# A change to a kernel

A Trainium2 kernel in raw Bass. Each change is traced through the code before it is run; then its result is given, and at the end why.

## The inputs

From the reference program:

~~~python
D_MODEL = 1024
BATCH = 1
SEQ = 512
DEPTH = 2
DEC_BATCH = 1
DEC_SEQ = 32
PAST_LEN = 512
CHUNK = 64
N_RET_HEADS = 4
RET_DK = 128
RET_DV = 256
RET_ROPE_THETA = 10000.0
N_DIFF_HEADS = 8
DIFF_HD = 64
DIFF_ROT = DIFF_HD // 4
ROPE_THETA = 500000.0
Q_BLOCK = 128
D_FF = 2816
CONV_W = 3
EPS = 1e-6
RET_QK = N_RET_HEADS * RET_DK
RET_V = N_RET_HEADS * RET_DV
DIFF_W = N_DIFF_HEADS * 2 * DIFF_HD
SPLITS = (RET_QK, RET_QK, RET_V, RET_V, DIFF_W, DIFF_W, DIFF_W, D_MODEL, D_MODEL)
IN_W = sum(SPLITS)
kernel_name = 'hybrid_retention_diffattn_streaming_step'
_drawn_inputs = setup_inputs
def setup_inputs(seed: int = 0) -> dict:
    key = jax.random.key(seed)
    ks = jax.random.split(key, 24)
    def nrm(k, shape, scale):
        return jax.random.normal(k, shape, jnp.float32) * scale
    return {
        'x_prompt': nrm(ks[0], (BATCH, SEQ, D_MODEL), 1.0),
        'x_sample': nrm(ks[1], (DEC_BATCH, DEC_SEQ, D_MODEL), 1.0),
        'cache_k': nrm(ks[2], (DEPTH, DEC_BATCH, PAST_LEN, N_DIFF_HEADS, 2 * DIFF_HD), 1.0),
        'cache_v': nrm(ks[3], (DEPTH, DEC_BATCH, PAST_LEN, N_DIFF_HEADS, 2 * DIFF_HD), 1.0),
        'state_ret': nrm(ks[4], (DEPTH, DEC_BATCH, N_RET_HEADS, RET_DK, RET_DV), 0.5),
        'state_conv': nrm(ks[5], (DEPTH, DEC_BATCH, CONV_W - 1, 2 * D_FF), 1.0),
        'norm1_g': 1.0 + nrm(ks[6], (DEPTH, D_MODEL), 0.05),
        'w_in': nrm(ks[7], (DEPTH, D_MODEL, IN_W), D_MODEL ** -0.5),
        'ret_norm_g': 1.0 + nrm(ks[8], (DEPTH, RET_DV), 0.05),
        'q_norm_g': 1.0 + nrm(ks[9], (DEPTH, DIFF_HD), 0.05),
        'k_norm_g': 1.0 + nrm(ks[10], (DEPTH, DIFF_HD), 0.05),
        'lambda_q1': nrm(ks[11], (DEPTH, DIFF_HD), 0.1),
        'lambda_k1': nrm(ks[12], (DEPTH, DIFF_HD), 0.1),
        'lambda_q2': nrm(ks[13], (DEPTH, DIFF_HD), 0.1),
        'lambda_k2': nrm(ks[14], (DEPTH, DIFF_HD), 0.1),
        'diff_norm_g': 1.0 + nrm(ks[15], (DEPTH, 2 * DIFF_HD), 0.05),
        'w_branch_a': nrm(ks[16], (DEPTH, RET_V, D_MODEL), RET_V ** -0.5),
        'w_branch_b': nrm(ks[17], (DEPTH, DIFF_W, D_MODEL), DIFF_W ** -0.5),
        'w_out': nrm(ks[18], (DEPTH, D_MODEL, D_MODEL), D_MODEL ** -0.5),
        'norm2_g': 1.0 + nrm(ks[19], (DEPTH, D_MODEL), 0.05),
        'w_up': nrm(ks[20], (DEPTH, D_MODEL, 2 * D_FF), D_MODEL ** -0.5),
        'conv_w': nrm(ks[21], (DEPTH, CONV_W, 2 * D_FF), CONV_W ** -0.5),
        'conv_b': nrm(ks[22], (DEPTH, 2 * D_FF), 0.02),
        'w_down': nrm(ks[23], (DEPTH, D_FF, D_MODEL), D_FF ** -0.5),
    }
def setup_inputs(seed=0):
    import zlib
    import numpy as np
    out = dict(_drawn_inputs(seed))
    spreads = {}
    factors = {'conv_b': 2.787}
    for name, (base, spread) in spreads.items():
        noise = np.random.default_rng([zlib.crc32(name.encode()), seed]).standard_normal(out[name].shape)
        drawn = base * np.exp(spread * noise) if base else spread * noise
        out[name] = __import__('jax').numpy.asarray(drawn.astype(out[name].dtype))
    for name, factor in factors.items():
        out[name] = (out[name] * factor).astype(out[name].dtype)
    return out
~~~

## The kernel

This version passes the check below. Parts that the changes do not touch are left out, as marked.

~~~python
from contextlib import ExitStack, contextmanager
import numpy as np
import concourse.bass as bass
from concourse import mybir
F32 = mybir.dt.float32
F32R = mybir.dt.float32r
ALU = mybir.AluOpType
ACT = mybir.ActivationFunctionType
AX = mybir.AxisListType.X
ds = bass.ds
P = 128
DEPTH = 2
D_MODEL = 1024
# ... lines 14 to 18 left out
NT = SEQ // P
TILES = NT + 1
ROWS = [P] * NT + [DEC]
RET_HEADS, RET_DK, RET_DV = 4, 128, 256
DIFF_HEADS, DIFF_HD, DIFF_ROT = 8, 64, 16
HW = 2 * DIFF_HD
CHUNK = 64
D_FF = 2816
# ... lines 27 to 33 left out
FB = FT // 2
# ... lines 35 to 54 left out
    decay = np.where(rel[:, None, :] >= 0, np.exp(log_g[None, :, None] * np.maximum(rel, 0)[:, None, :]), 0) * ks
# ... lines 56 to 62 left out
        np.eye(P, dtype=f), rc.reshape(P, -1), rs.reshape(P, -1), dc.reshape(P, -1), dsn.reshape(P, -1),
# ... lines 64 to 81 left out
class Stream:
# ... lines 83 to 90 left out
    def layers(self):
# ... lines 92 to 95 left out
        self.layer, self.phase, self.index, self.here, self.waited = None, "end", None, {}, {}
# ... lines 97 to 117 left out
    def at(self, sem, key=None, k=None):
        if k is None:
            k = self.known.keys[(self.phase, sem, key)] if self.known else 1
        k = max(k, self.waited.get(sem, k))
        if sem in self.pending and k > self.waited[sem]:
            self.settle()
        self.waited[sem] = k
        self.pending.add(sem)
        if self.known is None:
            return self.handles(sem), 1
        c = self.known
        if self.phase == "P":
            return self.handles(sem), k
        value = c.per.get("P", {}).get(sem, 0) + k
        if self.phase == "end":
            return self.handles(sem), value + DEPTH * c.layer(sem)
        value += c.start(self.phase).get(sem, 0)
        if c.layer(sem):
            value = self.layer * c.layer(sem) + value
        each = c.per.get(self.phase, {}).get(sem, 0)
        if self.index is not None and each:
            value = self.index * each + value
        return self.handles(sem), value
    def own(self):
        sem, k = self.last or (self.step, self.here.get(self.step, 0))
        return self.at(sem, k=k)
    def up(self, sem, key=None, n=1):
        self.pending.clear()
        self.here[sem] = self.here.get(sem, 0) + n
        if key is not None:
            assert (self.phase, sem, key) not in self.seen.keys, (self.phase, sem, key)
            self.seen.keys[(self.phase, sem, key)] = self.here[sem]
        if n == 1:
            self.last = (sem, self.here[sem])
        return self.handles(sem), n
    def note(self, sem, key):
        self.seen.keys[(self.phase, sem, key)] = self.here[sem]
    def settle(self):
        self.e.sem_inc(self.handles("settled"), 1)
        self.pending.clear()
# ... lines 158 to 160 left out
def program(nc, A, known):
# ... lines 162 to 164 left out
    with ctx:
# ... lines 166 to 179 left out
        at = 0
# ... lines 181 to 205 left out
        odif = sb("odif", [P, TILES, D_MODEL])
# ... lines 207 to 210 left out
        with ExitStack() as s:
# ... lines 212 to 217 left out
            aT = sb("aT", [P, 2, SEQ], F32, s)
# ... lines 219 to 226 left out
            rinv = sb("rinv", [P, 4, 3], F32, s)
# ... lines 228 to 231 left out
                decay = sb("decay", [P, 2, SEQ], F32, s2)
# ... lines 233 to 254 left out
            up = sb("up", [P, 2, 2, GP + 2], F32, s)
# ... lines 256 to 264 left out
        def pv(bank, rows, n, off=0):
            return ps[0:rows, BANK[bank] + off:BANK[bank] + off + n]
# ... lines 267 to 269 left out
        def units(phase, l, i):
            if phase == "D":
                return [cols("w_in", l, i * UC + COL[n]) for n in ("qd", "kd", "vd", "ga")]
            if phase == "R":
                out = []
                for hh in range(2):
                    q = [(0, P, W["w_in"][ds(l, 1), :, ds(i * 2 * P + hh * P + COL["qr"], P)]),
                         (P, P, W["w_in"][ds(l, 1), :, ds(i * 2 * P + hh * P + COL["kr"], P)])]
# ... lines 278 to 283 left out
            if phase == "F":
                out = []
                for j in range(FB):
                    out.append([(0, P, W["w_up"][ds(l, 1), :, ds(i * FB * P + j * P, P)]),
                                (P, P, W["w_up"][ds(l, 1), :, ds(i * FB * P + j * P + D_FF, P)])])
                for hf in range(2):
                    k0 = 0
                    for nk in DOWN[hf]:
                        out.append((nk, W["w_down"][ds(l, 1), ds(i * FB * P + k0 * P, nk * P), hf * 512:hf * 512 + 512]))
# ... lines 293 to 300 left out
        def cache_load(S, e, l, i, hh):
            for buf, name in ((kc_n, "cache_k"), (vc_n, "cache_v")):
                src = A[name][ds(l, 1), 0, :, ds(i * 2 + hh, 1), :]
                e.dma_start(buf[:, :, :], src.rearrange("a (c p) h d -> p (a c h) d", p=P)).then_inc(*S.up(f"cache{hh}", "kv" if name == "cache_v" else None, n=16))
        def kv_store(S, e, l, i, name, buf):
            dst = A[f"new_{name}_prompt"][ds(l, 1), 0, :, ds(i * 2, 2), :].rearrange("a (c p) h d -> p (a c) h d", p=P)
            e.dma_start(dst, buf[:, 0:NT, :].rearrange("p c (h d) -> p c h d", h=2)).then_inc(*S.up("kv_out", (name, 0), n=16))
            dst = A[f"new_{name}_sample"][ds(l, 1), 0, :, ds(i * 2, 2), :].rearrange("a s h d -> s a h d")
            e.dma_start(dst, buf[0:DEC, NT:TILES, :].rearrange("p c (h d) -> p c h d", h=2)).then_inc(*S.up("kv_out", (name, 4), n=16))
        def sync_program(S):
# ... lines 311 to 347 left out
            with S.layers() as l:
                for phase, _ in ORDER:
                    with S.body(phase) as i:
                        us = units(phase, l, i)
                        assert len(us) == UNITS[phase]
                        if phase == "D":
                            for j, what in enumerate(us):
                                load_unit(j, what)
                                if j == 1:
                                    e.wait_ge(*S.at("o_ready", k=0))
                                    e.wait_ge(*S.at("t_ready", k=0))
                                    e.wait_ge(*S.at("pool_step", k=0))
                                    cache_load(S, e, l, i, 0)
# ... lines 361 to 367 stand in the diff
                                    e.wait_ge(*S.at("act_free_t", k=0))
                                    e.wait_ge(*S.at("dve_free_t", k=0))
# ... lines 370 to 376 stand in the diff
                                             .rearrange("a h d e -> d (a h e)")).then_inc(*S.up("sin_in", ("s", hh), n=16))
                        else:
                            for j, what in enumerate(us):
                                load_unit(j, what)
            e.wait_ge(*S.at("w_ready", k=-2))
# ... lines 382 to 385 left out
            for m in range(TILES):
                dst = A["y_prompt"][0, m * P:(m + 1) * P, :] if m < NT else A["y_sample"][0]
                e.dma_start(dst, x[0:ROWS[m], m, :]).then_inc(*S.up("y_out", "y%d" % m, n=16))
# ... lines 389 to 436 left out
        def pe_program(S):
            e = S.e
            free = {}
            def acquire(bank, act=0, dve=0):
                if bank not in free:
                    free[bank] = {"act": 0, "dve": 0, "last": ("act", "dve")}
                b = free[bank]
                for who in b["last"]:
                    e.wait_ge(*S.at(f"{who}_free_{bank}", k=b[who]))
                b["last"] = tuple(w for w, n in (("act", act), ("dve", dve)) if n)
                b["act"] += act
                b["dve"] += dve
# ... lines 449 to 458 left out
            def t_tile(j, col, half, X, act=0, dve=0, bank=None):
                bank = bank or mm_bank()
                acquire(bank, act, dve)
# ... lines 462 to 504 left out
            def norm(key):
                for c in range(KC):
                    if c == 0:
                        e.wait_ge(*S.at("dve_step", ("xn", key)))
                    feature_transposes(lambda m: xn[0:ROWS[m], m, c * P:(c + 1) * P], f"s{c % 2}", ("norm", c), 1, 1)
            S.prime("mm_ready", 1)
            S.prime("pe_step", 1)
            S.prime("o_ready", 1)
# ... lines 513 to 524 left out
            with S.layers():
                with S.body("N"):
                    start()
                    acquire("s0b")
                    acquire("s1b")
                    norm("n")
                with S.body("D"):
# ... lines 532 to 535 left out
                    def cached_keys(hh):
                        e.wait_ge(*S.at(f"cache{hh}", "kv"))
                        acquire("t", act=1)
# ... lines 539 to 542 left out
                    def queries(m):
                        if m == 1:
                            e.wait_ge(*S.at("dve_step", ("rope", "q")))
                            for hh in range(2):
                                feature_transposes(lambda m: rawq[0:ROWS[m], m, hh * P:(hh + 1) * P], f"s{hh}", ("q", hh), 1, 2)
# ... lines 548 to 551 left out
                    for hh in range(2):
                        if hh == 0:
                            e.wait_ge(*S.at("dve_step", ("rope", "k")))
                        feature_transposes(lambda m: rawk[0:ROWS[m], m, hh * P:(hh + 1) * P], f"s{hh}", ("k", hh), 1, 0)
                    steps = [(hh, ib) for hh in range(2) for ib in range(TILES)]
                    def scores(n):
                        hh, ib = steps[n]
                        bank = f"s{n % 2}"
                        if ib < NT:
                            acquire(bank, act=1)
# ... lines 562 to 573 left out
                        else:
                            acquire(bank, act=1)
# ... lines 576 to 580 left out
                    def weighted(n):
                        hh, ib = steps[n]
                        e.wait_ge(*S.at("dve_step", ("a", n)))
                        if ib < NT:
                            acquire("t", act=1)
# ... lines 586 to 588 left out
                        else:
                            acquire("t", act=2, dve=2)
                            S.settle()
                            for c in range(TILES):
                                ins = e.transpose(pv("t", ROWS[c], 2 * DEC, c * 2 * DEC),
                                                  prob[0:2 * DEC, n % 2, c * P:c * P + ROWS[c]], ident[0:2 * DEC, 0:2 * DEC])
# ... lines 595 to 601 stand in the diff
                                e.wait_ge(*S.at("act_free_mm1", ("v", 3)))
                                e.wait_ge(*S.at("act_free_mm0", ("v", 2)))
                            for jb in range(ib + 1):
                                ins = e.matmul(pv("o", P, HW), aT[:, n % 2, jb * P:(jb + 1) * P],
                                               vd[:, jb, hh * HW:(hh + 1) * HW], start=(jb == 0), stop=(jb == ib))
                        else:
                            e.wait_ge(*S.at("dve_free_t", ("aT", n)))
                            e.wait_ge(*S.at("dve_step", ("rest", "v")))
                            for c in range(TILES):
                                r = ROWS[c]
                                v = vc_n[:, c, :] if c < NT else vd[0:DEC, NT, hh * HW:(hh + 1) * HW]
                                ins = e.matmul(pv("o", DEC, HW), aTs[0:r, c, :], v, start=(c == 0), stop=(c == NT))
                        ins.then_inc(*S.up("o_ready", (hh, ib)))
                    def gate_tile(t):
                        t_tile(3, t // 2, t % 2, hl1, act=1)
# ... lines 617 to 629 stand in the diff
                with S.body("R"):
                    start()
                    tile[0] = 0
                    for hh in range(2):
                        u = 3 * hh
# ... lines 635 to 637 left out
                        for v in range(2):
                            feature_transposes(lambda m: rk[0:ROWS[m], m, v * P:(v + 1) * P], f"s{v}", ("qk", hh, v), 1, 0)
                        e.wait_ge(*S.at("w_ready", k=u + 2))
                        def rscores(jb):
                            n = SEQ - jb * P
                            if jb == 0:
                                e.wait_ge(*S.at("act_free_s0", ("qk", hh, 0)))
                                e.wait_ge(*S.at("act_free_s1", ("qk", hh, 1)))
                                acquire("s0", dve=2)
                            if jb == 2:
                                acquire("s1", dve=2)
# ... lines 649 to 651 left out
                        def outs(ib):
                            bank = "to"[ib % 2]
                            acquire(bank, act=1, dve=1)
# ... lines 655 to 658 left out
                            ins.then_inc(*S.up(("t_ready", "o_ready")[ib % 2], ("o", hh, ib)))
# ... lines 660 to 669 left out
                        acquire("s0", dve=1)
                        S.settle()
# ... lines 672 to 676 left out
                        acquire("t", act=1, dve=1)
                        e.wait_ge(*S.at("dve_step", ("qx", hh)))
                        e.wait_ge(*S.at("sin_in", ("s", hh)))
                        S.settle()
                        e.matmul(pv("t", DEC, RET_DV), sTs_x[:, :], vr[0:DEC, NT, :], start=True, stop=False)
                        e.matmul(pv("t", DEC, RET_DV), qx[:, :], sin[:, :], start=False, stop=True).then_inc(*S.up("t_ready", ("os", hh)))
                        acquire("o", act=1)
# ... lines 684 to 686 left out
                        ins.then_inc(*S.up("o_ready", ("sfin", hh)))
                        acquire("s1", dve=1)
                        e.matmul(pv("s1", P, RET_DV), kz[0:DEC, NT, :], vr[0:DEC, NT, :], start=True, stop=True).then_inc(*S.up("s_ready", ("snew", hh)))
                with S.body("M"):
# ... lines 691 to 701 left out
                    for c in range(KC):
                        feature_transposes(lambda m: oret[0:ROWS[m], m, c * P:(c + 1) * P], f"s{c % 2}", ("ret", c), 1, 2)
                    e.wait_ge(*S.at("act_step", ("hl", "ret")))
                    e.wait_ge(*S.at("dve_step", ("lo", "ret", KC - 1)))
                    def dif_chunk(c):
                        if c == 0:
                            e.wait_ge(*S.at("dve_step", ("odif", "done")))
                        feature_transposes(lambda m: odif[0:ROWS[m], m, c * P:(c + 1) * P], f"s{c % 2}", ("dif", c), 1, 1)
# ... lines 710 to 720 left out
                with S.body("F"):
# ... lines 722 to 729 left out
                    def conv_rows():
                        acquire("t", dve=1)
# ... lines 732 to 736 left out
                    for hf in range(2):
                        for m, bank in enumerate(DOWN_BANKS):
                            acquire(bank, act=int(m == NT), dve=1)
                        acquire("s1b")
# ... lines 741 to 763 left out
                                elif q == nk - 1:
                                    ready(ins, ("end", j))
                                kc += 1
                            j += 1
# ... lines 768 to 774 stand in the diff
                n = prep_len(phase, j)
                s = j % 2
                if part == 0:
                    if phase != "P":
                        if j >= 2:
# ... lines 780 to 784 left out
                if part == 0:
                    e.activation(whi[:, s, a:b], raw[:, s, a:b], ACT.Copy)
                else:
                    e.activation(whi[:, s, a:b], raw[:, s, a:b], ACT.Copy).then_inc(*S.up("hi_ready", ("hi", j)))
# ... lines 789 to 796 left out
            def rest_copy(bank, key, prev, n=UC):
# ... lines 798 to 800 left out
                e.activation(rest[:, 0:n], ps[DEC:2 * DEC, BANK[bank]:BANK[bank] + n], ACT.Copy).then_inc(*S.up(f"act_free_{bank}", ("rest",) + key))
            def norm(key):
                for m in range(TILES):
                    r = ROWS[m]
# ... lines 805 to 813 left out
                for c in range(KC):
                    g = vecs[:, ds(S.layer, 1), (c if S.phase == "N" else KC + c):(c if S.phase == "N" else KC + c) + 1].rearrange(
# ... lines 816 to 820 left out
                    S.settle()
                    e.activation(hl1[:, c, 0, :], pv(f"s{c % 2}", P, TOK), ACT.Copy, scale=g).then_inc(*S.up(f"act_free_s{c % 2}", ("norm", c)))
# ... lines 823 to 825 left out
                e.activation(xs[:, :, :, :].rearrange("p c v s -> p (c v) s"),
                                hl1[:, :, :, SEQ:TOK].rearrange("p c v s -> p (c v) s"), ACT.Copy).then_inc(*S.up("act_step", key=("xs", key)))
# ... lines 828 to 838 left out
            with S.layers() as l:
                with S.body("N"):
                    norm("n")
                with S.body("D") as p:
                    prev = None
                    t = 0
                    for u, (name, buf) in enumerate((("q", rawq), ("k", rawk), ("v", vd))):
                        for m in range(TILES):
                            bank = f"mm{t % 2}"
                            t += 1
                            if m == 0:
                                e.wait_ge(*S.at("dve_step", k=0))
                                e.wait_ge(*S.at("dve_free_o", k=0))
                                e.wait_ge(*S.at("kv_out", k=0))
                                e.wait_ge(*S.at("o_ready", k=0))
                                hi("D", u + 1, 0)
                                hi("D", u + 1, 1)
                            if m < NT:
                                e.wait_ge(*S.at("mm_ready", ("N", u, m)))
                                e.activation(buf[:, m, :], pv(bank, P, UC), ACT.Copy).then_inc(*S.up(f"act_free_{bank}", (name, m)))
# ... lines 859 to 872 left out
                            if u == 2 and m == 2:
                                for hh in range(2):
                                    e.wait_ge(*S.at("s_ready", ("q", hh)))
                                    e.activation(qz[0:DIFF_HD, hh, 0:TOK], pv(f"s{hh}", DIFF_HD, TOK), ACT.Copy,
                                                 scale=DIFF_HD ** -0.5).then_inc(*S.up(f"act_free_s{hh}", ("q", hh)))
                    e.wait_ge(*S.at("t_ready", ("kc", 0)))
                    e.activation(kcT[:, :], pv("t", P, PAST), ACT.Copy).then_inc(*S.up("act_free_t", ("kc", 0)))
                    def gate(tt):
                        bank = f"mm{(15 + tt) % 2}"
                        e.wait_ge(*S.at("mm_ready", ("T", 3, tt // 2, tt % 2)))
                        e.wait_ge(*S.own())
                        S.settle()
                        e.activation(mer[:, ds(p * 2 + tt // 2, 1), (tt % 2) * HALF:(tt % 2 + 1) * HALF].rearrange("p a b -> p (a b)"),
                                        pv(bank, P, HALF), ACT.Tanh, scale=0.5).then_inc(*S.up(f"act_free_{bank}", ("ga", tt)))
                    steps = [(hh, ib) for hh in range(2) for ib in range(TILES)]
                    def exps(n):
                        hh, ib = steps[n]
# ... lines 890 to 894 left out
                        if ib < NT:
                            k = (ib + 1) * P
                            for c in range(2):
                                src = pv(f"s{b}", P, k, c * 512)
                                dst = prob[:, b, c * 512:c * 512 + k]
                                i = e.activation(dst, src, ACT.Exp, bias=nmax[:, b, c:c + 1], accum_out=sums[:, b, c:c + 1])
# ... lines 901 to 907 left out
                    def turn(n):
                        hh, ib = steps[n]
                        e.wait_ge(*S.at("t_ready", ("a", n)))
                        if n >= 2:
                            e.wait_ge(*S.at("o_ready", steps[n - 2]))
                        e.wait_ge(*S.own())
                        if ib < NT:
                            e.activation(aT[:, n % 2, 0:(ib + 1) * P], pv("t", P, (ib + 1) * P), ACT.Copy).then_inc(*S.up("act_free_t", ("aT", n)))
                        else:
# ... lines 917 to 922 stand in the diff
                    for hh in range(2):
                        e.wait_ge(*S.at("s_ready", ("k", hh)))
                        e.activation(kdT[:, hh, :], pv(f"s{hh}", P, TOK), ACT.Copy).then_inc(*S.up(f"act_free_s{hh}", ("k", hh)))
                    exps(0)
                    e.wait_ge(*S.at("dve_step", ("rope", "k")))
                    kv_store(S, e, l, p, "k", rawk)
                    exps(1)
                    e.wait_ge(*S.at("dve_step", ("rest", "v")))
# ... lines 931 to 948 stand in the diff
                    for hh in range(2):
                        for u, buf in ((0, rk), (1, vr), (2, gs)):
                            for m in range(TILES):
                                bank = f"mm{t % 2}"
                                t += 1
                                j = 3 * hh + u
                                if m == 0 and hh == 0 and u == 0:
                                    for s in ("dve_step", "s_ready", "o_ready", "t_ready", "dve_free_t", "dve_free_o", "dve_free_s0", "dve_free_s1", "kv_out"):
# ... lines 957 to 962 left out
                                if m == 0 and hh == 1 and u == 2:
                                    e.wait_ge(*S.at("dve_free_t", ("os", 0)))
                                    e.wait_ge(*S.at("dve_free_o", ("o", 0, 3)))
# ... lines 966 to 969 left out
                                if m < NT:
                                    e.wait_ge(*S.at("mm_ready", ("N", j, m)))
                                    if u == 2:
                                        e.wait_ge(*S.own())
                                        e.activation(gs[:, m, :], pv(bank, P, UC), ACT.Tanh, scale=0.5).then_inc(*S.up(f"act_free_{bank}", key))
                                    else:
                                        e.activation(buf[:, m, :], pv(bank, P, UC), ACT.Copy).then_inc(*S.up(f"act_free_{bank}", key))
                                else:
                                    rest_copy(bank, ("N", j, m), prev)
                                    prev = ("rest", hh, u)
                                    if u == 2:
                                        e.wait_ge(*S.at("dve_step", ("gsum", hh)))
                                        e.wait_ge(*S.own())
                                        e.activation(gs[0:DEC, NT, :], rest[:, 0:UC], ACT.Tanh, scale=0.5).then_inc(*S.up("act_step", key=("gs", hh)))
# ... lines 984 to 986 left out
                            if u == 1:
                                for v, dst in ((0, qrT), (1, krT)):
                                    e.wait_ge(*S.at("s_ready", ("qk", hh, v)))
                                    e.wait_ge(*S.own())
                                    e.activation(dst[:, :], pv(f"s{v}", P, TOK), ACT.Copy).then_inc(*S.up(f"act_free_s{v}", ("qk", hh, v)))
                        squares(S, e, hh, NT, i)
                        e.wait_ge(*S.at("o_ready", ("sfin", hh)))
# ... lines 994 to 998 left out
                        e.activation(sout[:, 0, :], pv("o", P, RET_DV), ACT.Copy).then_inc(*S.up("act_free_o", ("sfin", hh)))
                        for b, (name, w, key) in enumerate((("state_ret_prompt", "act_free_o", ("sfin", hh)),
                                                            ("state_ret_sample", "dve_free_s1", ("snew", hh)))):
                            e.wait_ge(*S.at(w, key))
                            e.dma_start(A[name][ds(l, 1), 0, ds(i * 2 + hh, 1)].rearrange("a h d e -> d (a h e)"),
                                                 sout[:, b, :]).then_inc(*S.up(f"st_out{b}", ("st", hh), n=16))
                with S.body("M"):
                    for j in range(16):
                        kind = j // 4
                        if kind == 0:
                            for tt in range(4):
# ... lines 1010 to 1014 left out
                                if j == 0 and tt == 0:
                                    for s in ("t_ready", "o_ready", "s_ready", "dve_step", "dve_free_t"):
                                        e.wait_ge(*S.at(s, k=0))
                                e.activation(tb[:, 2 * j + tt // 2, (tt % 2) * HALF:(tt % 2 + 1) * HALF], pv(bank, P, HALF),
                                                ACT.Tanh, scale=0.5).then_inc(*S.up(f"act_free_{bank}", ("gb", j, tt)))
                            if j == 0:
                                sqv = oret_sq[:, :, :]
                                e.wait_ge(*S.at("dve_free_o", k=0))
                                for q in range(2):
# ... lines 1024 to 1026 left out
                                    e.activation(sqv, odif[:, :, q * 512:(q + 1) * 512], ACT.Square).then_inc(*S.up("act_step", key=("sqd", q)))
                            if j == 3:
                                for c in range(KC):
                                    g = vecs[:, ds(l, 1), 2 * KC + c % 2:2 * KC + c % 2 + 1].rearrange("p a b -> p (a b)")
# ... lines 1031 to 1035 left out
                                    e.activation(hl1[:, c, 0, :], pv(f"s{c % 2}", P, TOK), ACT.Copy, scale=g).then_inc(*S.up(f"act_free_s{c % 2}", ("ret", c)))
                                e.wait_ge(*S.own())
                                e.activation(rest[0:DEC, 0:2], ident[0:DEC, 0:2], ACT.Copy).then_inc(*S.up("act_step", key=("hl", "ret")))
                        elif kind == 1:
                            u = j - 4
                            for tt in range(4):
# ... lines 1042 to 1044 left out
                                if tt % 2:
# ... lines 1046 to 1049 left out
                                    e.activation(hl2[:, c, 0, :], pv(f"s{c % 2}", P, TOK), ACT.Copy, scale=gd[:, ds(l, 1)]).then_inc(*S.up(f"act_free_s{c % 2}", ("dif", c)))
                        elif kind == 2:
                            u = j - 8
                            for tt in range(4):
# ... lines 1054 to 1061 left out
                                e.activation(hl1[:, c, 0, h0:h0 + HALF], mer[:, c, h0:h0 + HALF], ACT.Copy, scale=0.5).then_inc(*S.up("act_step", key=("mhi", j, tt)))
                            if u == 3:
                                e.wait_ge(*S.at("dve_step", ("lo", "mer")))
                                e.wait_ge(*S.own())
                                e.activation(xs[:, :, :, :].rearrange("p c v s -> p (c v) s"),
                                                hl1[:, :, :, SEQ:TOK].rearrange("p c v s -> p (c v) s"), ACT.Copy).then_inc(*S.up("act_step", key=("xs", "mer")))
# ... lines 1068 to 1072 left out
                with S.body("F") as f:
                    for s in ("dve_step", "s_ready", "dve_free_s0", "dve_free_s1", "dve_free_t", "cs_out", "st_out0", "st_out1", "mm_ready"):
                        e.wait_ge(*S.at(s, k=0))
                    def first_tap(j, s):
# ... lines 1077 to 1085 left out
                        e.activation(ca[:, s, :], up[:, j % 2, s, 0:GP], ACT.Identity, bias=w(5), scale=w(2)).then_inc(
                            *S.up("act_step", key=("tap0", j, s)))
                    def half_tanh(j):
                        e.wait_ge(*S.at("dve_step", ("conv2", j, 1)))
                        e.wait_ge(*S.own())
                        e.activation(th[:, :], ca[:, 1, :], ACT.Tanh, scale=0.5).then_inc(*S.up("act_step", key=("th", j)))
                    def gated_hi(j):
                        e.wait_ge(*S.at("dve_step", ("af", j)))
                        e.wait_ge(*S.own())
                        e.activation(act[:, j, 0, :], af[:, :], ACT.Copy).then_inc(*S.up("act_step", key=("ahi", j)))
                    def sample_rows(n):
# ... lines 1097 to 1099 left out
                        e.activation(acts[:, k0:k1, :, :].rearrange("p c v s -> p (c v) s"),
                                     act[:, k0:k1, :, GP - DEC:GP].rearrange("p c v s -> p (c v) s"),
                                     ACT.Copy).then_inc(*S.up("act_step", key=("acts", n)))
                    for j in range(FB):
# ... lines 1104 to 1115 left out
                        e.activation(up[:, b, 0, 2:2 + HALF], pv(b0, P, HALF), ACT.Copy).then_inc(*S.up(f"act_free_{b0}", ("ua", j, 0)))
# ... lines 1117 to 1122 left out
                        e.activation(up[:, b, 0, 2 + HALF:2 + SEQ], pv(b1, P, SEQ - HALF), ACT.Copy).then_inc(*S.up(f"act_free_{b1}"))
                        e.activation(up[:, b, 0, 4 + SEQ:4 + TOK], pv(b1, P, DEC, SEQ - HALF), ACT.Copy).then_inc(
# ... lines 1125 to 1140 left out
                    for q in range(2):
                        name = ("state_conv_prompt", "state_conv_sample")[q]
                        for s in range(2):
                            dst = A[name][ds(l, 1), 0, :, ds(f * FB * P + s * D_FF, FB * P)].rearrange(
                                "a t (c p) -> c (a t) p", p=P)
                            e.dma_start(dst, csT[s * FB:(s + 1) * FB, 2 * q:2 * q + 2, :]).then_inc(*S.up("cs_out", ("cs", q, s), n=16))
        def squares(S, e, hh, ib, i):
# ... lines 1148 to 1154 left out
            e.activation(junk, pv(bank, r, RET_DV), ACT.Square,
                                  accum_out=ssr[0:r, ib, ds(i * 2 + hh, 1)]).then_inc(*S.up(f"act_free_{bank}", key))
        def dve_program(S):
# ... lines 1158 to 1209 left out
            with S.layers() as l:
                with S.body("N"):
# ... lines 1212 to 1221 left out
                    e.memset(odif[:, NT, :], 0.0).then_inc(*S.up("dve_step"))
                    e.memset(nmax[:, :, :], 0.0).then_inc(*S.up("dve_step"))
                with S.body("D") as p:
                    lreg = l
                    def sample_sum(buf, bank, key, name):
# ... lines 1227 to 1230 left out
                        e.memset(rinv[:, 0, 2:3], 0.0).then_inc(*S.up("dve_step", key=("rest", name)))
# ... lines 1232 to 1237 left out
                    def qk_apply(buf, name, v):
# ... lines 1239 to 1243 left out
                        e.tensor_tensor(b3, b3, qkg[:, ds(lreg, 1), v, :].broadcast_to([P, 20, DIFF_HD]), ALU.mult).then_inc(*S.up("dve_step"))
# ... lines 1245 to 1273 left out
                    steps = [(hh, ib) for hh in range(2) for ib in range(TILES)]
                    def maxes(n):
                        hh, ib = steps[n]
# ... lines 1277 to 1286 left out
                            e.tensor_reduce(nmax[:, b, :], v[:, :, 0:k], AX, ALU.max, negate=True).then_inc(*S.up("dve_step", key=("max", n)))
                        else:
                            e.wait_ge(*S.own())
                            e.tensor_reduce(nmax[0:2 * DEC, b, 0:1], pv(f"s{b}", 2 * DEC, TOK), AX, ALU.max, negate=True).then_inc(*S.up("dve_step", key=("max", n)))
                    def combine(n):
# ... lines 1292 to 1297 stand in the diff
                            e.reciprocal(rinv[:, n % 4, 0:2], sums[:, b, :]).then_inc(*S.up("dve_step"))
                            e.wait_ge(*S.own())
                            e.scalar_tensor_tensor(out=rinv[:, n % 4, 2:3], in0=sums[:, b, 0:1], scalar=lam[:, ds(lreg, 1)], in1=rinv[:, n % 4, 1:2], op0=ALU.mult, op1=ALU.mult).then_inc(*S.up("dve_step"))
                            e.wait_ge(*S.own())
                            e.scalar_tensor_tensor(out=prob[:, b, 0:k], in0=prob[:, b, 512:512 + k], scalar=rinv[:, n % 4, 2:3], in1=prob[:, b, 0:k], op0=ALU.mult, op1=ALU.add).then_inc(*S.up("dve_step", key=("a", n)))
                        else:
                            r = 2 * DEC
                            e.reciprocal(rinv[0:r, n % 4, 0:1], sums[0:r, b, 0:1]).then_inc(*S.up("dve_step"))
                            e.wait_ge(*S.own())
                            e.tensor_tensor(rinv[0:r, n % 4, 2:3], rinv[0:r, n % 4, 0:1], sgn[:, ds(lreg, 1)], ALU.mult).then_inc(*S.up("dve_step"))
                            e.wait_ge(*S.own())
                            e.tensor_scalar(prob[0:r, b, 0:TOK], prob[0:r, b, 0:TOK], rinv[0:r, n % 4, 2:3], None, ALU.mult).then_inc(*S.up("dve_step", key=("a", n)))
                    def weights_of_sample(n):
                        if steps[n][1] < NT:
                            return
                        v = pv("t", P, TILES * 2 * DEC).rearrange("p (c n) -> p c n", c=TILES)
                        e.wait_ge(*S.at("act_free_t", ("aTt", n)))
                        if n > 5:
                            e.wait_ge(*S.at("o_ready", (0, NT)))
                        e.wait_ge(*S.own())
# ... lines 1318 to 1334 stand in the diff
                        combine(n)
# ... lines 1336 to 1344 stand in the diff
                        t0 = 15 * hh
                        def sample_sum(buf, bank, key, u):
                            e.wait_ge(*S.at(f"act_free_{bank}", ("rest",) + key))
                            e.wait_ge(*S.own())
                            e.tensor_tensor(buf, pv(bank, DEC, UC), rest[:, 0:UC], ALU.add).then_inc(*S.up(f"dve_free_{bank}"))
                            e.wait_ge(*S.own())
                            e.memset(qx[:, 0:1], 0.0).then_inc(*S.up("dve_step", key=("rest", hh, u)))
                        if hh == 0:
                            for s in ("s_ready", "o_ready", "t_ready", "kv_out", "act_step", "act_free_t"):
# ... lines 1354 to 1381 left out
                        e.tensor_tensor(kz[:, :, :], rk[:, :, P:2 * P], zeta[:, :, ds(head, 1)].broadcast_to([P, TILES, P]), ALU.mult).then_inc(*S.up("dve_step", key=("kz", hh)))
# ... lines 1383 to 1385 left out
                        e.tensor_tensor(qx[:, :], qrT[:, SEQ:TOK], xi[:, ds(head, 1), :].rearrange("p a b -> p (a b)"), ALU.mult).then_inc(*S.up("dve_step", key=("qx0", hh)))
                        def gate(m):
                            bank = f"mm{(t0 + 10 + m) % 2}"
                            e.wait_ge(*S.at(f"act_free_{bank}", ("gr", hh, m)))
                            e.wait_ge(*S.own())
                            e.scalar_tensor_tensor(out=gs[:, m, :], in0=gs[:, m, :], scalar=1.0, in1=pv(bank, P, UC), op0=ALU.add, op1=ALU.mult).then_inc(*S.up(f"dve_free_{bank}", ("gr", hh, m)))
# ... lines 1392 to 1399 left out
                        def gated(ib):
                            bank = "to"[ib % 2]
                            r = ROWS[ib]
# ... lines 1403 to 1405 left out
                            e.tensor_tensor(oret[0:r, ib, ds(head * RET_DV, RET_DV)], pv(bank, r, RET_DV), gs[0:r, ib, :], ALU.mult).then_inc(*S.up(f"dve_free_{bank}", key))
                        gate(0)
                        decayed(0)
                        decayed(1)
                        gate(1)
                        decayed(2)
                        decayed(3)
                        gate(2)
# ... lines 1414 to 1420 left out
                        gate(3)
# ... lines 1422 to 1439 left out
                        e.scalar_tensor_tensor(out=sout[:, 1, :], in0=sin[:, :], scalar=g32[:, ds(head, 1)], in1=pv("s1", P, RET_DV), op0=ALU.mult, op1=ALU.add).then_inc(*S.up("dve_free_s1", ("snew", hh)))
                with S.body("M"):
# ... lines 1442 to 1448 left out
                    for m in range(TILES):
# ... lines 1450 to 1452 left out
                        e.tensor_tensor(v, v, rstd[0:r, m * 8:m * 8 + 8].unsqueeze(2).broadcast_to([r, DIFF_HEADS, HW]), ALU.mult).then_inc(*S.up("dve_step", key=("odif", "done") if m == NT else None))
                    e.wait_ge(*S.at("act_free_o", k=0))
# ... lines 1455 to 1472 left out
                    for u in range(4):
                        j = 4 + u
                        for t in range(4):
# ... lines 1476 to 1483 left out
                            if t % 2:
                                e.wait_ge(*S.at(f"act_free_s{c % 2}", ("dif", c)))
                                e.wait_ge(*S.own())
                                e.scalar_tensor_tensor(out=hl2[:, c, 1, :], in0=pv(f"s{c % 2}", P, TOK), scalar=gd[:, ds(l, 1)], in1=hl2[:, c, 0, :].bitcast(F32), op0=ALU.mult, op1=ALU.subtract).then_inc(*S.up(f"dve_free_s{c % 2}", ("lo", "dif", c)))
# ... lines 1488 to 1518 left out
                with S.body("F") as f:
# ... lines 1520 to 1523 left out
                    for j in range(FB):
                        b = j % 2
                        w = lambda v, s: conv[:, ds(l, 1), v, ds(f * FB + (j + s * FT), 1)]
                        for s in range(2):
                            e.wait_ge(*S.own())
                            e.tensor_copy(up[:, b, s, SEQ + 2:SEQ + 4],
                                             conv[:, ds(l, 1), 0:2, ds(f * FB + (j + s * FT), 1)].rearrange("p a v c -> p (a v c)")).then_inc(*S.up("dve_step", key=("pads", j) if s else None))
# ... lines 1531 to 1622 left out
~~~

## The check

Each version is built for the chip and then run in the instruction-level simulator with its race detector on. The run must end, and the outputs must be finite and agree with the reference within bounds. A version can fail by a data race, a semaphore race, a deadlock, NaN or inf, wrong values, a read of memory that it has not written, or a refusal by the build. The simulator fills memory that was never written with NaN and refuses most reads of bytes that still belong to an earlier tile.

## Change 1, to the kernel above

~~~diff
--- before.py
+++ after.py
@@ -361,7 +361,7 @@
                         elif phase == "R":
                             for j, what in enumerate(us):
                                 load_unit(j, what)
-                                if j == 0:
+                                if j == 1:
                                     e.wait_ge(*S.at("pe_step", k=0))
                                     e.wait_ge(*S.at("dve_step", k=0))
                                     e.wait_ge(*S.at("act_step", k=0))
@@ -370,7 +370,7 @@
                                     e.wait_ge(*S.at("dve_free_o", k=0))
                                     e.dma_start(decay[:, :, :].rearrange("p h n -> p (h n)"),
                                                          A["tab_decay"][:, ds(i * 2 * SEQ, 2 * SEQ)]).then_inc(*S.up("decay_in", "d", n=16))
-                                if j in (0, 3):
+                                if j in (1, 4):
                                     hh = j // 3
                                     e.wait_ge(*(S.at("dve_free_s1", ("snew", 0)) if hh else S.at("dve_free_s1", k=0)))
                                     e.dma_start(sin[:, :], A["state_ret"][ds(l, 1), 0, ds(i * 2 + hh, 1)]
@@ -595,7 +595,7 @@
                             ins.then_inc(*S.up("t_ready", ("a", n)))
                     def values(n):
                         hh, ib = steps[n]
-                        acquire("o", dve=1)
+                        acquire("o", act=1)
                         if ib < NT:
                             e.wait_ge(*S.at("act_free_t", ("aT", n)))
                             if n == 0:
@@ -617,13 +617,15 @@
                     scores(0)
                     scores(1)
                     for n in range(10):
-                        if n in GATE_AT:
-                            gate_tile(GATE_AT.index(n) + 1)
                         if n == 7:
                             cached_keys(1)
                         if n + 2 < 10:
                             scores(n + 2)
+                        if n in GATE_AT[0:2]:
+                            gate_tile(GATE_AT.index(n) + 1)
                         weighted(n)
+                        if n == GATE_AT[2]:
+                            gate_tile(3)
                         if n:
                             values(n - 1)
                     values(9)
@@ -768,7 +770,7 @@
                         if hf == 0:
                             conv_rows()
         SOFF = [0, 512, 896, 1152]
-        GATE_AT = (0, 4, 8)
+        GATE_AT = (0, 7, 9)
         def act_program(S):
             e = S.e
             def hi(phase, j, part):
@@ -917,6 +919,15 @@
                             v = pv("t", P, TILES * 2 * DEC).rearrange("p (c n) -> p c n", c=TILES)
                             e.activation(aTt[:, 0:NT, :], v[:, 0:NT, DEC:2 * DEC], ACT.Copy).then_inc(*S.up("act_free_t"))
                             e.activation(aTt[0:DEC, NT, :], v[0:DEC, NT, DEC:2 * DEC], ACT.Copy).then_inc(*S.up("act_free_t", ("aTt", n)))
+                    def out(n):
+                        hh, ib = steps[n]
+                        r = ROWS[ib]
+                        e.wait_ge(*S.at("o_ready", (hh, ib)))
+                        e.wait_ge(*S.own())
+                        S.settle()
+                        dst = odif[0:r, ib, ds(p * 2 * HW + hh * HW, HW)]
+                        e.activation(dst, pv("o", r, HW), ACT.Copy, scale=rinv[0:r, n % 4, 0:1] if ib < NT else 1.0).then_inc(
+                            *S.up("act_free_o", key=("o", n)))
                     hi("D", 4, 0)
                     hi("D", 4, 1)
                     gate(0)
@@ -931,18 +942,23 @@
                     e.wait_ge(*S.own())
                     kv_store(S, e, l, p, "v", vd)
                     for n in range(10):
-                        if n in GATE_AT:
-                            gate(GATE_AT.index(n) + 1)
                         if n == 7:
                             e.wait_ge(*S.at("t_ready", ("kc", 1)))
                             e.wait_ge(*S.own())
                             e.activation(kcT[:, :], pv("t", P, PAST), ACT.Copy).then_inc(*S.up("act_free_t", ("kc", 1)))
+                        if n in GATE_AT[0:2]:
+                            gate(GATE_AT.index(n) + 1)
                         turn(n)
+                        if n:
+                            out(n - 1)
                         if n + 2 < 10:
                             exps(n + 2)
                         if n == 5:
                             e.wait_ge(*S.at("o_ready", (0, NT)))
                             cache_load(S, e, l, p, 1)
+                        if n == GATE_AT[2]:
+                            gate(3)
+                    out(9)
                 with S.body("R") as i:
                     prev = None
                     t = 0
@@ -1292,6 +1308,8 @@
                         hh, ib = steps[n]
                         b = n % 2
                         e.wait_ge(*S.at(f"act_free_s{b}", ("exp", n)))
+                        if n >= 4:
+                            e.wait_ge(*S.at("act_free_o", ("o", n - 4)))
                         e.wait_ge(*S.own())
                         if ib < NT:
                             k = (ib + 1) * P
@@ -1318,17 +1336,6 @@
                         e.tensor_tensor(aTs[:, 0:NT, :], v[:, 0:NT, 0:DEC], aTt[:, 0:NT, :], ALU.add).then_inc(*S.up("dve_free_t"))
                         e.wait_ge(*S.own())
                         e.tensor_tensor(aTs[0:DEC, NT, :], v[0:DEC, NT, 0:DEC], aTt[0:DEC, NT, :], ALU.add).then_inc(*S.up("dve_free_t", ("aT", n)))
-                    def out(n):
-                        hh, ib = steps[n]
-                        r = ROWS[ib]
-                        e.wait_ge(*S.at("o_ready", (hh, ib)))
-                        dst = odif[0:r, ib, ds(p * 2 * HW + hh * HW, HW)]
-                        if ib < NT:
-                            e.wait_ge(*S.own())
-                            e.tensor_scalar(dst, pv("o", P, HW), rinv[:, n % 4, 0:1], None, ALU.mult).then_inc(*S.up("dve_free_o", key=("o", n)))
-                        else:
-                            e.wait_ge(*S.own())
-                            e.tensor_copy(dst, pv("o", r, HW)).then_inc(*S.up("dve_free_o", ("o", n)))
                     maxes(0)
                     maxes(1)
                     for n in range(10):
@@ -1336,9 +1343,6 @@
                         if n + 2 < 10:
                             maxes(n + 2)
                         weights_of_sample(n)
-                        if n:
-                            out(n - 1)
-                    out(9)
                 with S.body("R") as i:
                     for hh in range(2):
                         head = i * 2 + hh
~~~

### Trace

1. The diff, in order.
- Sync, body R: the `decay` load moves from after `load_unit(0)` to after unit 1; the `sin` loads move from j = 0, 3 to j = 1, 4.
- PE `values`: `acquire("o", dve=1)` becomes `act=1`.
- PE loop: gate tile 1 follows `scores(2)` at n=0, tile 2 follows `scores(9)` at n=7, tile 3 follows `weighted(9)`. These use banks mm0, mm1, mm0.
- `GATE_AT` becomes (0, 7, 9).
- ACT gains `out(n)`: it reads PSUM `o` and `rinv[.., n%4, 0:1]`, writes `odif` and increments `act_free_o`. Its gate order is changed to match PE.
- DVE `combine` waits on `act_free_o` ("o", n-4) for n >= 4. DVE `out` goes, and with it the `o_ready` waits and all `dve_free_o` increments in D.

2. Sync indices. `hh = j // 3` gives 0 for j=1 and 1 for j=4, so the keys ("s",0) and ("s",1) stay. The wait `("snew", 0)` now comes after load 4 instead of load 3. PE's matmuls up to `snew` 0 use the weights of units 0 to 2 alone, and the `sin` load at j=1 precedes load 2. Unit 2 then waits for the end of D, and nothing in D needs R's unit 2: the visible `hi("D", 4, ..)` reaches only one unit past D's four. The body of `load_unit` is left out. No cycle is visible.

3. Bank `o`. For n=0, `acquire` starts from counts 0 and waits on both owners. For n=1 it waits on `act_free_o` at 1, which is `out(0)`. For n=9 it waits on 9, which is `out(8)`. `start()` and D's opening lines are left out; R's first acquire of `o` waits on both owners if `free` is cleared there. No other `act_free_o` increment is printed in D, so ten per trip agree.

4. Can the engines block each other?
- n=0: PE runs `scores(2)`, gate tile 1, `weighted(0)`. `scores(2)` needs `exps(0)`, issued before the loop. ACT runs gate(1), `turn(0)`, `exps(2)`.
- n=5: ACT `turn(5)` needs `weighted(5)`, whose bank `t` needs the two ACT and two DVE releases of step 4. `out(4)` needs `values(4)`, which needs `aTs` from DVE step 4. That step needs only `turn(4)`.
- n=7: PE issues `cached_keys(1)`, `scores(9)`, gate tile 2, `weighted(7)`. ACT copies `kcT`, does gate(2), then `turn(7)`. `scores(9)` needs `exps(7)` from ACT trip 5.
- n=9: PE does `weighted(9)`, gate tile 3, `values(8)`, `values(9)`. ACT does `turn(9)`, `out(8)`, gate(3), `out(9)`. Tile 3 needs mm0, released by gate(1), so `out(8)` is reachable; `values(9)` needs `out(8)` and DVE's `aTs`.
- DVE `combine(n)` needs `out(n-4)`, in ACT trip n-3, while `combine(n-3)` is already past.
Every chain goes back to an earlier trip.

5. Is `rinv` overwritten while ACT reads it? Step 4 writes slot 0, read by `out(0)`, and waits for it; step 9 writes slot 1, read by `out(5)`, and waits for it. In the next trip of D, `combine(0)` rewrites slot 0 after `out(8)`. Gate(3) waits `S.own()` after `out(8)`, and `combine(0)` waits for the new `("exp", 0)`, which ACT issues later. Slots 2 and 3 follow likewise. The `rest` memset touches column 2 only, while `out` reads column 0.

6. Is the value there? `out(n)` waits `o_ready`. PE reached it after `dve_step ("a", n)`, which follows the reciprocal. The ScalarE page of the Trainium skill allows a [128,1] pointer scale, and ScalarE may read PSUM as fp32. The sample branch takes scale 1.0 and writes 32 rows, as the old copy did. The DVE memset of `odif[:, NT, :]` in N precedes ACT through `dve_step, k=0` at D's start.

7. Does DVE lose an order with its removed `o_ready` waits? `aTs` written at step 9 has its own wait `o_ready (0, NT)`. At step 4 of the next trip the previous `values(9)` must be over: `combine(4)` waits for `out(0)` of this trip, which waits for `values(0)`, later on PE. DVE's R list still holds `o_ready`. In M, the ACT squares of `odif` stand between ACT's writes and the printed DVE multiply.

8. Who else used `dve_free_o` as D's end? ACT's R list has `o_ready` itself, so it keeps PE's order. Sync's list before the `decay` DMA is `pe_step`, `dve_step`, `act_step`, `act_free_t`, `dve_free_t`, `dve_free_o`, all k=0, with neither `o_ready` nor `act_free_o`. Formerly D's tenth `dve_free_o` increment was DVE `out(9)`, after `o_ready (1, NT)`, so the DMA followed the whole of `values(8)` and `values(9)`. Now `dve_free_o` has no increment in D, and that wait is met by what R of the previous layer left.

9. Do the remaining waits cover those matmuls? `act_free_t` ends at `turn(9)` with ("aTt", 9). `dve_free_t` ends at ("aT", 9), before `values(9)` begins. DVE's printed `dve_step` ends with ("a", 9). PE's printed D increments after `weighted(9)` are on `mm_ready`, inside the gate tile, and `o_ready`. `act_step` carries no increment in the printed ACT tail. The moved `load_unit(1)` concerns raw weights, and its waits are left out. So sync may issue `decay` while PE still reads `aT`, `aTs`, `vd` and `vc_n`, and while ACT `out(8)` reads `rinv`.

10. Does `decay` (2·512·4 = 4096 bytes per partition) share bytes with any of these? `aT` and `rinv` come from an `ExitStack` named `s`, `decay` from `s2`. The four lines between `rinv` and `decay` are left out. If `s2` nests inside the same `s`, `decay` cannot cover `aT` or `rinv`; if a second `s` opens there, as separate phase regions would have, it can. R's own previous trip explains little of the list: no DVE read of bank `o` touches `decay`. A wait on `dve_free_o` before this DMA is useful chiefly as the end of D's value matmuls, which points to shared bytes. This is an inference from the wait list, since the allocation lines are not printed.

11. Correction to step 8 for the `sin` DMA: it sits behind the same list plus `dve_free_s1, k=0`, so it has the same gap at j=1. At j=4 PE and ACT are already in R and the gap is gone. DMA engines do not wait on semaphores; here only the waits on the issuing queue can order these two loads after the reads by PE and ACT, so nothing later protects either transfer.

12. Weighing. Banks, counts, slots of `rinv`, gate order and operands all close. The exposed place is the R preload on sync: its proxy for D's last matmuls no longer moves, and no printed wait replaces it. If the R buffers reuse D's space, a read of D data and the `decay` or `sin` write are unordered on every schedule, and the detector would meet this at the first D to R passage. If the space is disjoint, the version should pass. The forecast leans to the race.

Verdict before the run: it fails with a data race (chance of passing: 39 in 100).

### Result

The version failed with a data race.

~~~text
RaceCondition: Single-core race (core 0)
WRITE(decay) without proper synchronization with prior op READ(aT) which is PE instruction #2207, but this WRITE is only synchronized with PE instructions through #2180. The current op is SDMA packets on HWDGE queue of SP (qSPDynamicHW) engines 0,1,2,3,4,5,6,7,8,9,10,11,12,13,14,15 (#82 on engine 0).
Prior Instruction I-2418 :  PE Matmult out=[dt.float32@ps_set+3584:[[4096, 128], [1, 128]]] in=[dt.float32@vd_set+640:[[1280, 128], [1, 128]], dt.float32@aT_set+256:[[1024, 128], [1, 128]]] start_tensor_calc=False stop_tensor_calc=False tile_size=(128, 128) tile_position=(0, 0) 
Current Instruction I-313 :  SP DMACopy out=[dt.float32@decay_set:[[1024, 128], [1, 1024]], R64[SP_bcreg0_lo:SP_bcreg0_hi]] in=[dt.float32@in_tab_decay_dram_set:R[SP_tmp_311][[2048, 128], [1, 1024]], R64[SP_bcreg0_lo:SP_bcreg0_hi]] queue=qSPDynamicHW mode=Copy oob_is_err=True cce_op=AluOpType.bypass single_packet=False ant_dge_precooked=True  update:S[decay_in]+=16
~~~

## Trying a fix

Step 9 found it. READ(aT) is PE #2207, whose offsets vd_set+640 and aT_set+256 mean `values(8)`, hh=1, jb=2. The WRITE(decay) DMA is synchronized only through PE #2180. `o_ready` at k=0 must follow the emptied `dve_free_o` wait.

~~~diff
--- before.py
+++ after.py
@@ -369,4 +369,5 @@
                                     e.wait_ge(*S.at("dve_free_t", k=0))
                                     e.wait_ge(*S.at("dve_free_o", k=0))
+                                    e.wait_ge(*S.at("o_ready", k=0))
                                     e.dma_start(decay[:, :, :].rearrange("p h n -> p (h n)"),
                                                          A["tab_decay"][:, ds(i * 2 * SEQ, 2 * SEQ)]).then_inc(*S.up("decay_in", "d", n=16))
~~~

The wait counts D's tenth `o_ready`, after `values(9)`. That matmul's `acquire` already waited for `out(8)`, the last reader of `rinv`; `out(9)` scales by 1.0. `decay` and the `sin` load behind it are both covered, and D's end needs no R load after unit 1, so no cycle shows. DVE's and ACT's R lists already hold `o_ready`. The remaining risk is a left-out line that used `dve_free_o` as D's end. Chance of passing: 85 in 100.

The patched version passed the check.

The run confirms that the `o_ready` wait closes this race in the simulator; the patched version was not run on a chip. It cures the fault: the DMA queue now waits for D's value matmuls. It gives up any overlap of the R preload with them and, in R's second trip, with the first trip's last `sfin` matmuls. That D's end needs no later R load rests partly on the left-out body of `load_unit`.

## Why change 1 failed

The rule, from the architecture page of the Trainium skill, is that engines run independently and unsynchronised access to the same memory is a real hazard. Before the change, D's last `dve_free_o` increment came from DVE `out(9)`, which had waited for `o_ready` (1, NT). A wait on DVE's release thus also proved that PE had finished.

On a chip the DMA could overwrite weights while PE reads them (not run).

The trace in hindsight. The forecast was right, by the right cause. Step 8 decided it, with step 9 showing that the remaining waits end before the last value matmuls.

One phrase of step 8 is false: the wait "is met by what R of the previous layer left". In layer 0 there is no previous layer, so earlier counts must meet it. Step 9 also speaks of "the moved `load_unit(1)`", but that load keeps its place: the diff moves the `decay` load and the first `sin` load past it.

Step 10 rested on left-out allocation lines and inferred the overlap from the wait list. The message settles it for `decay` and `aT`. It does not settle `aTs`, `vd`, `vc_n` or `rinv`. Step 2 left the body of `load_unit` open; the patched version keeps the moved loads and ran to its end.

Step 11's second gap, the `sin` load at j = 1, is not named by the message. In the patched version it follows the added wait on the same sync queue.

To carry over. When a bank's evacuation moves from one engine to another, search every queue for `k=0` waits on the old release semaphore, above all before a DMA into buffers of the next phase that may reuse this phase's space, and check which later event each wait still proves.
